# A change to a kernel

A Trainium2 kernel in raw Bass. Each change is traced through the code before it is run; then its result is given, and at the end why.

## The inputs

From the reference program:

~~~python
D_MODEL = 1024
BATCH = 1
SEQ = 512
DEPTH = 2
MEM_LEN = 256
D_FF = 2816
CONV_CH = 256
CONV_W = 31
SC_CH = 256
SC_W = 3
N_HEADS = 8
HEAD_DIM = 64
ATT_W = N_HEADS * HEAD_DIM
IDX_HEADS = 4
IDX_DIM = 64
TOPK_MAX = 256
Q_BLOCK = 128
ROPE_THETA = 10000.0
XA_HEADS = 4
XA_DIM = D_MODEL // XA_HEADS
MIX_W = CONV_CH + SC_CH + ATT_W
SPLIT_SIZES = (CONV_CH, CONV_CH,
               SC_CH, SC_CH, SC_CH,
               ATT_W, ATT_W, ATT_W,
               IDX_HEADS * IDX_DIM, IDX_DIM, IDX_HEADS)
N_IN = sum(SPLIT_SIZES)
SPLIT_POINTS = tuple(int(v) for v in np.cumsum(SPLIT_SIZES)[:-1])
IDX_SCALE = (IDX_HEADS ** -0.5) * (IDX_DIM ** -0.5)
RET_HEADS = 4
RET_QK_DIM = 64
RET_V_DIM = 128
RET_CHUNK = 128
DIFF_HEADS = 4
DIFF_HEAD_DIM = 64
DIFF_V_DIM = 2 * DIFF_HEAD_DIM
FFN_HIDDEN = ((int(math.ceil(8 * D_MODEL / 3)) + 255) // 256) * 256
NORM_EPS = 1e-6
RET_Q_W = RET_HEADS * RET_QK_DIM
RET_V_W = RET_HEADS * RET_V_DIM
DIFF_V_W = DIFF_HEADS * DIFF_V_DIM
def setup_inputs(seed=0):
    out = dict(first_inputs(seed))
    for name, value in second_inputs(seed + 1).items():
        if name != "x":
            out[name + "_2"] = value
    return out
def setup_inputs(seed=0):
    import zlib
    import numpy as np
    out = dict(_drawn_inputs(seed))
    spreads = {}
    factors = {'ffn1_norm': 3.291,
     'conf_ln_g': 4.903,
     'conf_ln_b': 4.841,
     'xa_norm': 8.0,
     'mem_norm': 8.0,
     'ffn2_norm': 5.337,
     'final_norm': 3.314,
     'ret_norm_2': 17.005,
     'diff_norm_2': 12.894,
     'ffn_norm_2': 2.979,
     'final_norm_2': 8.119}
    for name, (base, spread) in spreads.items():
        noise = np.random.default_rng([zlib.crc32(name.encode()), seed]).standard_normal(out[name].shape)
        drawn = base * np.exp(spread * noise) if base else spread * noise
        out[name] = __import__('jax').numpy.asarray(drawn.astype(out[name].dtype))
    for name, factor in factors.items():
        out[name] = (out[name] * factor).astype(out[name].dtype)
    return out
~~~

## The kernel

This version passes the check below. Parts that the changes do not touch are left out, as marked.

~~~python
import math
from contextlib import ExitStack, contextmanager, nullcontext
import numpy as np
import concourse.bass as bass
from concourse import mybir
F32 = mybir.dt.float32
F32R = mybir.dt.float32r
I32 = mybir.dt.int32
ACT = mybir.ActivationFunctionType
ALU = mybir.AluOpType
AX_X = mybir.AxisListType.X
P = 128
S = 512
D = 1024
F = 2816
KT = D // P
NQ = S // P
MEM = 256
RING = 4
CH = KT * P
HC = CH // 2
# ... lines 22 to 36 left out
C_ID, C_ONE, C_ROT, C_DIST, C_NEG, C_DEC, C_BIG, C_INV = 0, 128, 256, 384, 896, 1408, 1920, 2048
# ... lines 38 to 57 left out
F_GROUPS = [(0, 8), (8, 8), (16, 6)]
F_TILES = F // P
FAST = {0: 0, 3: 1, 4: 2, 7: 3, 9: 4, 11: 5}
FAST_PAIRS = 10
FAST_AT = [-4, 0, 4, 7]
def quick(q, g):
    return FAST[q] if q in FAST and (q or g) else None
S1, S3, S2, S4 = range(4)
# ... lines 66 to 70 left out
N_FFN = 2 * F_TILES + KT * len(F_GROUPS)
# ... lines 72 to 75 left out
O_WO = O_KV + 16
O_FFN2 = O_WO + 8
N_L1 = O_FFN2 + N_FFN
O2_OUT = 24
O2_FFN = O2_OUT + 8
N_L2 = O2_FFN + N_FFN
# ... lines 82 to 87 stand in the diff
ROPES, SCORES1, TRANS1, PV1, PVMM1 = 3, 32, 48, 12, 8
# ... lines 89 to 101 left out
def constants():
# ... lines 103 to 115 left out
    c[:, C_ONE:C_ONE + P] = 1.0
# ... lines 117 to 128 stand in the diff
    def done(self, eng, ins):
        ins.then_inc(self.sem, 1)
        self.k += 1
        eng.wait_ge(self.sem, self.base + self.k)
    @contextmanager
    def loop(self, eng, start, end, per):
        base, k = self.base, self.k
        with eng.Fori(start, end) as i:
            self.base = base + (i - start) * per
            yield i
            assert self.k == k + per, f"per should be {self.k - k}"
        self.base, self.k = base, k + per * (end - start)
def two_blocks(nc, A, out):
    ctx = ExitStack()
    with ctx:
        def sb(name, shape, dt=F32):
            return ctx.enter_context(nc.sbuf_tensor(name, shape, dt))
        def sem(name):
            return ctx.enter_context(nc.semaphore(name))
        x = sb("x", [P, KT * S])
        raw = sb("raw", [P, RING, CH])
        w_hi, w_lo = sb("w_hi", [P, RING, CH], F32R), sb("w_lo", [P, RING, CH], F32R)
# ... lines 151 to 185 left out
        def tile(t, k, n=1):
            if isinstance(k, int):
                return t[:, k * S:(k + n) * S]
            return t[:, bass.ds(k * S, n * S)]
# ... lines 190 to 203 left out
        w_sum = view(10752, 4 * HC)
# ... lines 205 to 247 left out
        ang, turns, cos_half, x_sq = view(9728, S), view(10752, S), view(11264, S), view(11776, NQ * D)
# ... lines 249 to 251 left out
        j_sq, j_sum = view(2048, 4096), view(6144, S)
# ... lines 253 to 272 left out
        raw_in = [sem(f"raw_in{i}") for i in range(RING)]
        setup_in, x_landed, mem_landed, stored = sem("setup_in"), [sem(f"x_landed{t}") for t in range(NQ)], sem("mem_landed"), sem("stored")
        j_squared, j_diag_set, j_bc, j_set, z_rounded = (sem(n) for n in ("j_squared", "j_diag_set", "j_bc", "j_set", "z_rounded"))
        y_scaled = [sem(f"y_scaled{t}") for t in range(NQ)]
# ... lines 277 to 282 stand in the diff
        t_src, t_made, t_rounded, t_split = sem("t_src"), sem("t_made"), sem("t_rounded"), sem("t_split")
        s_made, s_rounded, s_split = sem("s_made"), sem("s_rounded"), sem("s_split")
        w_mm, w_kept = sem("w_mm"), sem("w_kept")
        sq_sum, last_squared = sem("sq_sum"), sem("last_squared")
        stat_mm, stat_var, stat_inv, stat_diag, stat_bc, rstd_set = (
            sem(n) for n in ("stat_mm", "stat_var", "stat_inv", "stat_diag", "stat_bc", "rstd_set"))
# ... lines 289 to 317 left out
        chain_v, chain_a, chain_p = sem("chain_v"), sem("chain_a"), sem("chain_p")
# ... lines 319 to 329 stand in the diff
            def load_ffn(n, l, gate, up, down, ahead=0, fast=None):
                for g, (f0, fn) in enumerate(F_GROUPS):
                    for i in range(0 if f0 else ahead, fn // 2):
                        for j in range(4):
                            if j == 2 and fast is not None and (fast or g):
                                sp_e.wait_ge(s_made, i + 2 + FAST_PAIRS * fast + FAST_AT[g])
                            load(At(n + j, i), W[up if j % 2 else gate], l, 0, KT, (i * 2 + (f0 + j // 2)) * P)
                    n = n + 2 * fn
                    with sp_e.Fori(0, 2) as i:
                        for j in range(4):
                            if j == 2 and fast is not None:
                                sp_e.wait_ge(s_made, 2 + FAST_PAIRS * fast + FAST_AT[g + 1])
# ... lines 342 to 347 left out
            sp_e.dma_start(const[:, 0:2 * P], A["consts"][:, 0:2 * P]).then_inc(first_in, 16)
            sp_e.dma_start(par_in[0:2 * KT, 0:P], A["ffn1_norm"].rearrange("l (i c) -> (l i) c", c=P)).then_inc(first_in, 16)
            for t in range(NQ):
                sp_e.dma_start(x_in[:, t * D:(t + 1) * D], A["x"][0, t * P:(t + 1) * P, :]).then_inc(x_landed[t], 16)
# ... lines 352 to 374 left out
            for l in range(2):
                n = L1_AT[l]
                load_ffn(n, l, "ffn1_w_gate", "ffn1_w_up", "ffn1_w_down", ahead=1 - l, fast=FAST.get(4 * l))
                for c in range(N_IN1):
                    first, width = IN1[c if c < C_V else C_V + swapped(n + O_MIX + c, c - C_V)]
                    load(At(n + O_MIX + c), W["w_in"], l, 0, KT, first, width)
                    if c == 9:
                        sp_e.wait_ge(roped, ROPES * l + 1)
                        sp_e.dma_start(k_idx[64:P, :], k_idx[0:64, :]).then_inc(k_low, 16)
                load_plain(n + O_OUT, l, "w_out", 8)
                sp_e.wait_ge(o_ready, PV1 * l + 4)
# ... lines 386 to 398 left out
            for t in (0, 2, 1, 3):
                sp_e.wait_ge(y_scaled[t], 1)
                sp_e.dma_start(out[0, t * P:(t + 1) * P, :], y_out[:, t * D:(t + 1) * D]).then_inc(stored, 16)
            sp_e.wait_ge(stored, 16 * NQ)
        @block.tensor
        def _(pe):
            mm = nc.tensor.matmul
            def chunk(p, rhs_hi, rhs_lo, kn=KT, last=None, n=S, ks=None, order=None, to=None, after=None):
# ... lines 407 to 413 stand in the diff
                        pe.wait_ge(taken, after + RING + 1)
                s = p.slot
                for k in ks:
                    if last is not None and k >= kn - 2:
                        pe.wait_ge(last[0], last[1] - (kn - 1 - k))
# ... lines 419 to 426 left out
            def stat(q):
                pe.wait_ge(sq_sum, 8 * q - (q == 12))
# ... lines 429 to 442 left out
            def first_two(p, q, j, **kw):
                last = (u_ready, 8 * q + 8)
# ... lines 445 to 458 left out
            def fast_pair(p, m, fast):
                p1 = p.plus(1)
# ... lines 461 to 463 left out
                def plain_w(slot, half):
                    return lambda k: tuple(w[:, slot, half * HC + k * P:half * HC + (k + 1) * P] for w in (w_hi, w_lo))
                def summed_w(j):
                    return lambda k: tuple(w[:, j * HC + k * P:j * HC + (k + 1) * P] for w in (sum_hi, sum_lo))
                def plain_u(half, tokens):
                    return lambda k: tuple(u[:, (4 * half + k) * S + tokens * HS:(4 * half + k) * S + (tokens + 1) * HS]
# ... lines 470 to 476 stand in the diff
                pe.wait_ge(t_split, T_COUNT * (fast + 1))
                pe.wait_ge(s_split, m + 2)
                product(m5, summed_w(S1), summed_u(T1)).then_inc(w_mm, 1)
# ... lines 480 to 486 stand in the diff
                if k >= 2:
# ... lines 488 to 491 left out
            def ffn(n, q, f, end=False):
                for g, (f0, fn) in enumerate(F_GROUPS):
                    if g == 0:
                        if not q:
                            for k in range(KT):
                                pe.wait_ge(u_ready, k + 1)
                                chunk(At(n), u_hi, u_lo, ks=range(k, k + 1))
                        for j in range(0 if q else 1, 4):
                            if not q:
                                pe.wait_ge(x_set, j + 1)
                            first_two(At(n + j), q, j)
                            if not q and j == 1:
                                pe.wait_ge(x_set, KT)
                                pe.wait_ge(par_in_set, 16 * 15)
                                for t in range(3):
                                    ins = nc.tensor.transpose(bank[6][:, t * P:(t + 1) * P], par_in[:, t * P:(t + 1) * P], ident)
                                ins.then_inc(par_tr, 1)
                            if not q and j == 2:
                                spread(0)
                    with pe.Fori(1 if g == 0 else 0, fn // 2) as i:
                        for j in range(4 if quick(q, g) is None else 2):
                            chunk(At(n + j, i), u_hi, u_lo)
                        if quick(q, g) is not None:
                            fast_pair(At(n + 2, i), i + (FAST_PAIRS * FAST[q] + FAST_AT[g]), FAST[q])
                    n = n + 2 * fn
                    pe.wait_ge(f_ready, F_TILES * f + f0 + fn - 2)
                    if end and g == len(F_GROUPS) - 1:
                        for k in range(KT):
                            chunk(At(n + k), h_hi, h_lo, kn=fn, last=(f_ready, F_TILES * f + (f0 + fn)) if k == 0 else None)
                            if k >= 2:
                                result_transpose(k - 2)
                        result_transpose(6)
                        stat(12)
                        result_transpose(7)
                        continue
                    with pe.Fori(0, 2) as i:
                        for j in range(4):
                            chunk(At(n + j, i), h_hi, h_lo, kn=fn,
                                  last=(f_ready, F_TILES * f + (f0 + fn)) if j == 0 else None)
                    n = n + 8
            def plain(at, chunks, hi, lo, n=S, last=None):
                if last is not None:
                    pe.wait_ge(last[0], last[1] - 2)
                    for j in range(4):
                        chunk(At(at + j), hi, lo, n=n, last=last if j == 0 else None)
                with pe.Fori(0 if last is None else 1, chunks // 4) as i:
                    for j in range(4):
                        chunk(At(at + j, i), hi, lo, n=n)
            def transposes(e, src, blocks, to, width=P):
                for j in range(blocks):
                    ins = nc.tensor.transpose(bank[to][:, j * P:(j + 1) * P], src[:, j * P:(j + 1) * P], ident)
# ... lines 543 to 549 stand in the diff
                    pe.wait_ge(taken, after + RING + 1)
                for t, o in zip(blocks, outs):
                    for k in range(KT):
                        u = slice(k * n + t * P, k * n + (t + 1) * P)
                        mm(o, hi[:, u], two_slots(w_hi, p, k), start=k == 0, stop=False)
                        mm(o, hi[:, u], two_slots(w_lo, p, k), start=False, stop=False)
# ... lines 556 to 579 left out
            for l in range(2):
# ... lines 581 to 609 left out
                s0, t0 = SCORES1 * l, TRANS1 * l
# ... lines 611 to 710 left out
                s0, t0 = SCORES1 * l + 16, TRANS1 * l + 32
# ... lines 712 to 742 left out
            for l in range(2):
# ... lines 744 to 746 left out
                s0, t0, pv0, o0 = 2 * SCORES1 + 16 * l, 2 * TRANS1 + 16 * l, 2 * PVMM1 + 16 * l, 2 * PV1 + 4 * l
# ... lines 748 to 884 left out
                ffn(L + O2_FFN, 9 + 2 * l, 4 + l, end=l == 1)
        @block.scalar
# ... lines 887 to 905 stand in the diff
            def source(q, k, gain):
                if q in FAST:
                    a(tile(sums, k), tile(x, k), ACT.Copy, scale=col(gain)).then_inc(t_src, 1)
            def ffn(n, q, f, gain, more=True, joint=False):
# ... lines 910 to 919 stand in the diff
                        q2, q3 = p.plus(2), p.plus(3)
                        act.wait_ge(t_split, T_COUNT * (fast + 1))
# ... lines 922 to 945 stand in the diff
                        a(tanh_t, gate_t, ACT.Tanh, scale=0.5).then_inc(f_tanh, 1)
                        if fast is not None:
# ... lines 948 to 950 left out
                        a(tile(h_hi, 0), gate_t, ACT.Copy).then_inc(f_rounded, 1)
# ... lines 952 to 954 left out
                    with act.Fori(1 if g == 0 else 0, fn // 2) as i:
                        if fast is None:
                            for jj in range(2):
                                pair(At(n + 2 * jj, i), i * 2 + (f0 + jj), i * 2 + jj)
                        else:
                            fast_pairs(At(n, i), i + (FAST_PAIRS * fast + FAST_AT[g]), i * 2 + f0, i * 2)
                    n = n + 2 * fn
                    end = g == len(F_GROUPS) - 1
                    if not (q or g):
# ... lines 964 to 970 stand in the diff
                            source(q + 1, k, gain + k)
                        if not (q or g) and k in (3, 4, 5, 6):
                            round_summed(q, T_ORDER[k - 3])
                        if end and joint:
# ... lines 975 to 981 stand in the diff
                    after = q + 1 if end else q + g
                    with out_turns(act, after if end or not after else None) as turn:
                        for i in (turn if (end or not after) and after in FAST else [turn]):
# ... lines 985 to 987 left out
            def plain_finish(n, q, gain):
                with out_turns(act, q) as turn:
                    for i in (turn if q in FAST else [turn]):
                        for j in range(4):
                            step(At(n + j, i))
                            act.wait_ge(taken, At(n + j, i).no + RING + 1)
                            finish(q, i * 4 + j, i * 4 + (gain + j))
                            source(q, i * 4 + j, i * 4 + (gain + j))
            def values_stored(v0, n, c, dst, scales, to=None, more=True):
                p = At(n - c % 2)
                if c % 2:
                    act.wait_ge(tiles, p.no + 2)
                else:
                    act.wait_ge(v_mm, v0 + c // 2 + 1)
                for t in (2,) if c % 2 else (0, 1):
                    at = t * S + c // 2 * 2 * P
                    a(dst[:, at:at + 2 * P], block_at(p, t, to), ACT.Copy, scale=scales[:, t:t + 1]).then_inc(v_set, 1)
# ... lines 1005 to 1007 left out
            def keep_x(k):
                act.wait_ge(u_ready, k + 1)
                a(tile(x, k), bank[X_BANK[k]][:, :], ACT.Copy).then_inc(x_set, 1)
            round_weights(At(0), 0)
            act.wait_ge(par_set, 1)
            for k in range(KT):
                act.wait_ge(x_tr, k + 1)
                a(tile(u_hi, k), bank[X_BANK[k]][:, :], ACT.Copy, scale=col(G_FFN1 + k)).then_inc(u_rounded, 1)
# ... lines 1016 to 1020 left out
            round_weights(At(2), 0)
# ... lines 1022 to 1025 left out
                a(x_sq[:, t * D:(t + 1) * D], x_in[:, t * D:(t + 1) * D], ACT.Square, accum_out=var[:, t:t + 1]).then_inc(x_squared, 1)
# ... lines 1027 to 1033 stand in the diff
            a(sin_t[:, :], cos_t[:, :], ACT.Sin, scale=0.5)
            a(cos_half, cos_t[:, :], ACT.Sin, scale=0.5, bias=half_pi).then_inc(tab_sin, 1)
            for l in range(2):
                L = L1_AT[l]
                turned = from_slot(L + O_OUT)
                ffn(L, 4 * l, 2 * l, G_MIX + 8 * l)
                n0, q, r0 = L + O_MIX, 4 * l + 1, ROPES * l
                def mask_of(t):
                    act.wait_ge(topped, 3 * l + t)
                    a(work[t], work[t], ACT.Relu, scale=1e-8, bias=big).then_inc(masked, 1)
                for c in range(C_V2 + 1):
# ... lines 1045 to 1056 left out
                    if 0 <= p < C_AV:
                        act.wait_ge(idx_sined, C_AV * l + p + 1)
                        for h in range(4 if p else 2):
                            at, to = 32 * h, 32 * (h ^ 1)
                            act.dma_start(idx_halves[p][to:to + 32, :], y_buf[p % 2][at:at + 32, :]).then_inc(idx_changed[p], 16)
                    if C_Q <= p < C_V:
# ... lines 1063 to 1067 left out
                        for h in range(4):
                            at, to = 32 * h, 32 * (h ^ 1)
# ... lines 1070 to 1096 left out
                s0, t0 = SCORES1 * l, TRANS1 * l
# ... lines 1098 to 1170 left out
                s0, t0 = SCORES1 * l + 16, TRANS1 * l + 32
# ... lines 1172 to 1195 left out
            for l in range(2):
# ... lines 1197 to 1199 left out
                s0, t0, pv0, o0 = 2 * SCORES1 + 16 * l, 2 * TRANS1 + 16 * l, 2 * PVMM1 + 16 * l, 2 * PV1 + 4 * l
# ... lines 1201 to 1206 left out
                def squares(src, junk, sums, e):
                    for t in range(NQ):
                        ins = a(junk[:, t * P:(t + 1) * P], src[:, t * P:(t + 1) * P], ACT.Square, accum_out=sums[:, t:t + 1])
                    ins.then_inc(e, 1)
# ... lines 1211 to 1234 left out
                for c in range(24):
# ... lines 1236 to 1245 left out
                    if c in VALUES2:
                        k = VALUES2.index(c)
                        values_stored(v0 + k // 4 * 2, L + c, k % 4, dv_t if k < 4 else rv_t, token_scale,
                                      to=turned[0:2] if c >= 12 else turned[2:4], more=False)
# ... lines 1250 to 1297 left out
        def _(v):
            tt, ts, stt = nc.vector.tensor_tensor, nc.vector.tensor_scalar, nc.vector.scalar_tensor_tensor
            chain = Chain(chain_v)
            def rest_of_weights(p, ahead=RING):
                v.wait_ge(rounded, p.no + ahead + 1)
                tt(w_lo[:, p.slot, :], raw[:, p.slot, :], f32(w_hi[:, p.slot, :]), ALU.subtract).then_inc(split, 1)
# ... lines 1304 to 1349 left out
            def summed(q, j):
                t0 = T_COUNT * FAST[q]
                b11, b12, b22, b21 = t_sum
                if j == T1:
                    v.wait_ge(t_src, KT * (FAST[q] + 1))
# ... lines 1355 to 1364 left out
            def rest_of_summed(q, j):
                v.wait_ge(t_rounded, T_COUNT * FAST[q] + j + 1)
                stt(t_lo[:, j], t_sum[j], t_sign[j], f32(t_hi[:, j]), ALU.mult, ALU.subtract).then_inc(t_split, 1)
            def residual(p, k, factor):
                v.wait_ge(tiles, p.no + 1)
                stt(tile(x, k), bank[p.slot][:, :], factor, tile(x, k), ALU.mult, ALU.add).then_inc(taken, 1)
            def result(k):
                v.wait_ge(x_tr, 8 + k + 1)
# ... lines 1373 to 1378 stand in the diff
                        if f_at is not None:
                            v.wait_ge(f_ready, F_TILES * f + (f_at - 1) + 1)
                        v.wait_ge(tiles, p.no + 1)
                        tt(gate_t, bank[p.slot][:, :], rstd[:, :], ALU.mult).then_inc(taken, 1)
                    def up(p, f_at, h_at):
                        v.wait_ge(tiles, p.no + 1)
                        tt(up_t, bank[p.slot][:, :], rstd[:, :], ALU.mult).then_inc(taken, 1)
# ... lines 1386 to 1392 stand in the diff
                        v.wait_ge(w_kept, m + 1)
                        v.wait_ge(f_ready, F_TILES * f + f_at)
                        v.wait_ge(w_mm, m * 4 + 6)
                        tt(gate_t, bank[p.plus(1).slot][:, :], kept, ALU.add)
                        v.wait_ge(w_mm, m * 4 + 7)
                        chain.done(v, tt(part_2, bank[RING][:, 0:HS], kept[:, 0:HS], ALU.add))
                        chain.done(v, tt(gate_t[:, HS:S], gate_t[:, HS:S], part_2, ALU.add))
                        tt(gate_t, gate_t, rstd[:, :], ALU.mult).then_inc(taken, 1)
                    def fast_up(p, m, f_at, h_at):
# ... lines 1402 to 1405 left out
                        chain.done(v, stt(gate_t, tanh_t, 1.0, gate_t, ALU.add, ALU.mult))
                        tt(gate_t, gate_t, rstd[:, :], ALU.mult)
                        v.wait_ge(tiles, p.no + 1)
                        ins = stt(up_t[:, 0:HS], part_3, -1.0, bank[RING + 2][:, 0:HS], ALU.mult, ALU.subtract)
# ... lines 1410 to 1420 stand in the diff
                            for j in T_ORDER:
# ... lines 1422 to 1424 left out
                        up(At(n + 1), 0, 0)
# ... lines 1426 to 1432 stand in the diff
                        up(At(n + 3), 1, 1)
# ... lines 1434 to 1449 stand in the diff
                    end = g == len(F_GROUPS) - 1
# ... lines 1451 to 1458 stand in the diff
                            if k >= 3:
# ... lines 1460 to 1462 left out
                        continue
                    after = q + 1 if end else q + g
                    with out_turns(v, after if end or not after else None) as turn:
                        for i in (turn if (end or not after) and after in FAST else [turn]):
                            for j in range(4):
# ... lines 1468 to 1474 stand in the diff
                                        rest_of_summed(q, T_ORDER[k - 3])
                                    if k in (2, 3, 4, 5):
                                        summed(q, T_ORDER[k - 2])
                                if end:
# ... lines 1479 to 1491 left out
            v.sem_inc(split, RING)
            v.sem_inc(taken, RING)
            v.sem_inc(s_made, 2)
            v.sem_inc(s_split, 1)
            v.sem_inc(w_mm, 4)
# ... lines 1497 to 1543 left out
            for l in range(2):
# ... lines 1545 to 1609 left out
                for c in range(C_V2):
# ... lines 1611 to 1639 left out
                    if 3 <= p < 6:
                        for i in range(4 * p - 12, 4 * p - 8):
# ... lines 1642 to 1646 left out
                            base = work[t] if h else const[:, C_NEG + S - n:C_NEG + S]
# ... lines 1648 to 1658 left out
                s0, t0 = SCORES1 * l, TRANS1 * l
# ... lines 1660 to 1765 left out
                s0 = SCORES1 * l + 16
# ... lines 1767 to 1783 left out
            for l in range(2):
# ... lines 1785 to 1787 left out
                s0, t0, o0 = 2 * SCORES1 + 16 * l, 2 * TRANS1 + 16 * l, 2 * PV1 + 4 * l
# ... lines 1789 to 1815 left out
                def d_normalise(i):
                    b = i % 4
                    p0, p1 = d_s[b]
# ... lines 1819 to 1845 left out
                for c in range(24):
# ... lines 1847 to 1859 left out
                    elif c % 2:
                        k = VALUES2.index(c)
                        values_taken(v0 + k // 4 * 6, L + c, k % 4, dv_t if k < 4 else rv_t, token_scale,
                                     to=x_bank if c >= 12 else r_bank, more=False)
# ... lines 1864 to 1904 left out
            ts(var, bank[7][:, 0:NQ], 1.0 / D, EPS, ALU.mult, ALU.add).then_inc(stat_var, 1)
# ... lines 1906 to 1911 left out
        def _(pool):
            tt, ts = nc.gpsimd.tensor_tensor, nc.gpsimd.tensor_scalar
            chain = Chain(chain_p)
            def add_square(k):
                chain.done(pool, tt(square, tile(x, k), tile(x, k), ALU.mult))
                tt(sumsq, sumsq, square, ALU.add).then_inc(sq_sum, 1)
            def clear_sum():
                chain.done(pool, nc.gpsimd.memset(sumsq, 0.0))
# ... lines 1920 to 1932 stand in the diff
                        add_square(i * 4 + j)
                    pool.wait_ge(sq_sum, 8 * (q - 1) + 4 * i + 4)
            def norm_inv(q):
                pool.wait_ge(stat_var, q + 1)
# ... lines 1937 to 1964 stand in the diff
            nc.gpsimd.memset(big, BIG).then_inc(pool_set, 1)
            pool.wait_ge(pool_set, 3)
            norm_inv(0)
# ... lines 1968 to 1975 stand in the diff
                    ins = nc.gpsimd.memset(a_pad[i][:, 0:PAD], 0.0)
                ins.then_inc(pads, 1)
                for c in range(4, N_IN1):
                    for n in taps_at(c):
                        if n < 2:
                            continue
# ... lines 1982 to 1984 left out
                        tt(conv[n % 2], conv[n % 2], tap_t[n % 4], ALU.add).then_inc(tap_added, 1)
# ... lines 1986 to 2000 left out
                squares(L + O_OUT, 4 * l + 2)
                norm_inv(4 * l + 2)
                pool.wait_ge(mem_sq, 2 * l + 2)
                chain.done(pool, ts(mem_var, mem_var, 1.0 / D, EPS, ALU.mult, ALU.add))
# ... lines 2005 to 2012 stand in the diff
                turned = from_slot(L + O2_OUT)
# ... lines 2014 to 2022 left out
                    power(d_var, slice(4 * h, 4 * h + 4), d_var_set, 4 * l + h + 1, d_inv_set)
# ... lines 2024 to 2041 stand in the diff
# ... lines 2042 to 2046 left out
# ... lines 2047 to 2053 stand in the diff
           for name, a in arrays.items()}
# ... lines 2055 to 2058 left out
~~~

## The check

Each version is built for the chip and then run in the instruction-level simulator with its race detector on. The run must end, and the outputs must be finite and agree with the reference within bounds. A version can fail by a data race, a semaphore race, a deadlock, NaN or inf, wrong values, a read of memory that it has not written, or a refusal by the build. The simulator fills memory that was never written with NaN and refuses most reads of bytes that still belong to an earlier tile. The race detector takes semaphore waits and drains, with what follows from them, as order. Queue order serves between TensorE's matmuls and transposes, except in the row-tile case below; on another engine it does not order a compute instruction's write after an earlier compute instruction's read, whatever the distance. It also counts as data races, when nothing orders them, two engines on one PSUM bank and 32-partition quadrant, reads included; two matmuls from different row tiles of one tiling mode into one bank and quadrant; and two Pool instructions in which different Q7 cores both read or both write the same 16 partitions, the cores being counted from each operand's start partition. A wait on an engine's compute instruction covers its earlier compute instructions. Most reads of SBUF or PSUM bytes last written under another tensor's name are refused, padding included.

## Change 1, to the kernel above

~~~diff
--- before.py
+++ after.py
@@ -82,6 +82,7 @@
 L1_AT = [0, N_L1]
 FREE = -1
 L2_AT = [2 * N_L1, 2 * N_L1 + N_L2]
+N_ALL = L2_AT[1] + N_L2
 assert all((n + c) % RING < 3 for n in L2_AT for c in D_V + R_V)
 LAG = 3
 OUT_ORDER = [2, 3, 4, 5, 6, 0, 1, 7]
@@ -117,12 +118,18 @@
     return c
 class At:
     def __init__(self, base, i=0):
+        if isinstance(i, int):
+            base, i = base + RING * i, 0
         self.base, self.i = base, i
         self.slot, self.no, self.turn = base % RING, base + 4 * i, base // RING + i
     def plus(self, c):
         return At(self.base + c, self.i)
 def swapped(n, c):
     return c if (n - c % 2) % RING < 3 else c ^ 1
+FFN_AT = [0, O_FFN2, N_L1, N_L1 + O_FFN2, L2_AT[0] + O2_FFN, L2_AT[1] + O2_FFN]
+LOW = [c for n in FFN_AT for c in range(n + RING, n + N_FFN + RING) if c < N_ALL]
+def low_count(c):
+    return sum(b <= c and b % RING == c % RING for b in LOW)
 class Chain:
     def __init__(self, sem):
         self.sem, self.base, self.k = sem, 0, 0
@@ -277,6 +284,7 @@
         first_in, par_in_set, x_squared = sem("first_in"), sem("par_in_set"), sem("x_squared")
         rounded = sem("rounded")
         split = sem("split")
+        low_in = [sem(f"low_in{i}") for i in range(RING)]
         tiles = sem("tiles")
         taken = sem("taken")
         u_rounded, u_ready = sem("u_rounded"), sem("u_ready")
@@ -319,11 +327,17 @@
         W = {n: A[n].rearrange("l (k p) n -> l p k n", p=P) for n in (
             "ffn1_w_gate", "ffn1_w_up", "ffn1_w_down", "w_in", "w_out", "xa_wq", "xa_wkv", "xa_wo",
             "ffn2_w_gate", "ffn2_w_up", "ffn2_w_down", "w_in_2", "w_out_2", "w_gate_2", "w_up_2", "w_down_2")}
+        def wait_split(eng, p):
+            if p.base + (0 if isinstance(p.i, int) else RING) in LOW:
+                eng.wait_ge(low_in[p.slot], (low_count(p.base) + p.i) * 16)
+            else:
+                eng.wait_ge(split, p.no + RING + 1)
         block = ctx.enter_context(nc.Block())
         @block.sync
         def _(sp_e):
             def load(p, w, l, k0, kn, c, width=P):
-                sp_e.wait_ge(split, p.no + 1)
+                if p.base >= RING:
+                    wait_split(sp_e, p.plus(-RING))
                 dst = raw[:, p.slot, 0:kn * P].rearrange("p (k n) -> p k n", n=P)[:, :, 0:width]
                 cols = slice(c, c + width) if isinstance(c, int) else bass.ds(c, width)
                 sp_e.dma_start(dst, w[l, :, k0:k0 + kn, cols]).then_inc(raw_in[p.slot], 16)
@@ -407,7 +421,7 @@
                 order = order or range(kn)
                 ks = ks or order
                 if ks[0] == order[0]:
-                    pe.wait_ge(split, p.no + RING + 1)
+                    wait_split(pe, p)
                     if after is None:
                         pe.wait_ge(taken, p.no + 1)
                     elif after is not FREE:
@@ -470,7 +484,7 @@
                                            for u in (u_hi, u_lo))
                 def summed_u(j):
                     return lambda k: (t_hi[:, j, k, :], t_lo[:, j, k, :])
-                pe.wait_ge(split, p.no + RING + 1)
+                wait_split(pe, p)
                 pe.wait_ge(taken, p1.no + 1)
                 product(m1, plain_w(p.slot, 0), plain_u(0, 0))
                 product(m2, plain_w(p.slot, 1), plain_u(1, 0)).then_inc(tiles, 1)
@@ -480,7 +494,7 @@
                 product(m3, summed_w(S4), plain_u(1, 1)).then_inc(w_mm, 1)
                 product(m6, summed_w(S2), summed_u(T2)).then_inc(w_mm, 1)
                 product(m7, summed_w(S3), summed_u(T3)).then_inc(w_mm, 1)
-                pe.wait_ge(split, p1.no + RING + 1)
+                wait_split(pe, p1)
                 product(m4, plain_w(p1.slot, 1), summed_u(T4)).then_inc(tiles, 1)
             def result_transpose(k):
                 pe.wait_ge(z_rounded, k + 1)
@@ -543,7 +557,8 @@
                 ins.then_inc(e, 1)
             def values(p, hi, lo, blocks, outs, last, n=S, after=None):
                 if blocks[0] == 0:
-                    pe.wait_ge(split, p.no + RING + 2)
+                    wait_split(pe, p)
+                    wait_split(pe, p.plus(1))
                     if after is None:
                         pe.wait_ge(taken, p.no + 2)
                 if after is not None:
@@ -887,19 +902,22 @@
         def _(act):
             a = nc.scalar.activation
             chain = Chain(chain_a)
-            def round_weights(p, ahead=RING):
+            def round_weights(p, ahead=RING, negated=False):
                 act.wait_ge(raw_in[p.slot], (p.turn + (1 + ahead // 4)) * 16)
                 if ahead:
                     act.wait_ge(tiles, p.no + 1)
-                a(w_hi[:, p.slot, :], raw[:, p.slot, :], ACT.Copy).then_inc(rounded, 1)
+                ins = a(w_hi[:, p.slot, :], raw[:, p.slot, :], ACT.Copy)
+                if negated:
+                    ins = a(w_lo[:, p.slot, :], raw[:, p.slot, :], ACT.Copy, scale=-1.0)
+                ins.then_inc(rounded, 1)
             def finish(q, k, gain):
                 a(tile(u_hi, k), tile(x, k), ACT.Copy, scale=col(gain)).then_inc(u_rounded, 1)
             def keep_rstd(q):
                 act.wait_ge(stat_bc, q + 1)
                 a(rstd[:, :], bank[7][:, :], ACT.Copy).then_inc(rstd_set, 1)
-            def step(p, more=True):
+            def step(p, more=True, negated=False):
                 if more:
-                    round_weights(p)
+                    round_weights(p, negated=negated)
             def round_summed(q, j):
                 act.wait_ge(t_made, T_COUNT * FAST[q] + j + 1)
                 a(t_hi[:, j], t_sum[j], ACT.Copy, scale=t_sign[j]).then_inc(t_rounded, 1)
@@ -910,10 +928,10 @@
                 for g, (f0, fn) in enumerate(F_GROUPS):
                     fast = quick(q, g)
                     def pair(p, f_at, h_at):
-                        step(p)
+                        step(p, negated=True)
                         act.wait_ge(taken, p.no + RING + 1)
                         a(tanh_t, gate_t, ACT.Tanh, scale=0.5).then_inc(f_tanh, 1)
-                        step(p.plus(1))
+                        step(p.plus(1), negated=True)
                         act.wait_ge(f_prod, F_TILES * f + f_at + 1)
                         a(tile(h_hi, h_at), gate_t, ACT.Copy).then_inc(f_rounded, 1)
                     def fast_pairs(p, m, f_at, h_at):
@@ -922,24 +940,24 @@
                         act.wait_ge(s_made, m + 3)
                         act.wait_ge(w_mm, m * 4 + 4)
                         a(sum_hi[:, :], w_sum, ACT.Copy).then_inc(s_rounded, 1)
-                        step(p)
+                        step(p, negated=True)
                         act.wait_ge(taken, p.no + RING + 1)
                         a(tanh_t, gate_t, ACT.Tanh, scale=0.5).then_inc(f_tanh, 1)
-                        step(p.plus(1))
+                        step(p.plus(1), negated=True)
                         act.wait_ge(f_prod, F_TILES * f + f_at + 1)
                         a(tile(h_hi, h_at), gate_t, ACT.Copy).then_inc(f_rounded, 1)
-                        step(q2)
+                        step(q2, negated=True)
                         act.wait_ge(w_mm, m * 4 + 5)
                         a(kept, bank[q2.slot][:, :], ACT.Copy).then_inc(w_kept, 1)
                         act.wait_ge(taken, q2.no + RING + 1)
                         a(tanh_t, gate_t, ACT.Tanh, scale=0.5).then_inc(f_tanh, 1)
-                        step(q3)
+                        step(q3, negated=True)
                         act.wait_ge(f_prod, F_TILES * f + f_at + 2)
                         a(tile(h_hi, h_at + 1), gate_t, ACT.Copy).then_inc(f_rounded, 1)
                     if g == 0:
                         if q:
-                            step(At(n))
-                        step(At(n + 1))
+                            step(At(n), negated=True)
+                        step(At(n + 1), negated=True)
                         if q:
                             keep_rstd(q)
                         act.wait_ge(taken, n + RING + 1)
@@ -964,7 +982,7 @@
                         for k in range(KT):
                             a(tile(sums, k), tile(x, k), ACT.Copy, scale=col(G_FFN1 + k)).then_inc(t_src, 1)
                     def down(p, k, more):
-                        step(p, more)
+                        step(p, more, negated=True)
                         if end:
                             act.wait_ge(taken, p.no + RING + 1)
                             finish(q + 1, k, gain + k)
@@ -975,7 +993,7 @@
                             a(tile(j_sq, k), tile(x, k), ACT.Square, scale=col(G_FINAL + k)).then_inc(j_squared, 1)
                     if end and not more:
                         for k in range(KT):
-                            step(At(n + k), k < 4)
+                            step(At(n + k), k < 4, negated=True)
                             act.wait_ge(taken, n + k + RING + 1)
                             a(tile(z_in, k), tile(x, k), ACT.Copy, scale=col(gain + k)).then_inc(z_rounded, 1)
                         continue
@@ -1027,7 +1045,7 @@
             round_weights(At(3), 0)
             act.wait_ge(par_set, 2)
             a(lam_s, lam_s, ACT.Exp).then_inc(lam_exp, 1)
-            step(At(0))
+            step(At(0), negated=True)
             keep_rstd(0)
             act.wait_ge(tab_set, 1)
             act.wait_ge(pool_set, 4)
@@ -1373,6 +1391,7 @@
                 nc.vector.tensor_copy(y_out.rearrange("p (t d) -> p t d", t=NQ)[:, :, k * P:(k + 1) * P],
                                       bank[4 + k % 2][:, :].rearrange("p (t n) -> p t n", n=P)).then_inc(x_set, 1)
             def ffn(n, q, f, gain, factor, more=True):
+                v.sem_inc(split, N_FFN)
                 for g, (f0, fn) in enumerate(F_GROUPS):
                     fast = quick(q, g)
                     def gate(p, f_at):
@@ -1386,7 +1405,6 @@
                         v.wait_ge(f_tanh, F_TILES * f + f_at + 1)
                         chain.done(v, stt(gate_t, tanh_t, 1.0, gate_t, ALU.add, ALU.mult))
                         tt(gate_t, gate_t, up_t, ALU.mult).then_inc(f_prod, 1)
-                        rest_of_weights(p)
                         v.wait_ge(f_rounded, F_TILES * f + f_at + 1)
                         rest(tile(h_hi, h_at), tile(h_lo, h_at), gate_t, 1.0, f_ready)
                     def fast_gate(p, m, f_at):
@@ -1410,11 +1428,9 @@
                         ins.then_inc(taken, 1)
                         v.wait_ge(taken, p.no + RING + 1)
                         tt(gate_t, gate_t, up_t, ALU.mult).then_inc(f_prod, 1)
-                        rest_of_weights(p)
                         v.wait_ge(f_rounded, F_TILES * f + f_at + 1)
                         rest(tile(h_hi, h_at), tile(h_lo, h_at), gate_t, 1.0, f_ready)
                     if g == 0:
-                        rest_of_weights(At(n))
                         if q:
                             norm_scale(q)
                         if fast is not None:
@@ -1426,7 +1442,6 @@
                         if fast is not None:
                             for j in T_ORDER:
                                 rest_of_summed(q, j)
-                        rest_of_weights(At(n + 2))
                         gate(At(n + 2), 1)
                         if not q:
                             tables()
@@ -1434,16 +1449,13 @@
                     with chain.loop(v, 1 if g == 0 else 0, fn // 2, 2 if fast is None else 5) as i:
                         if fast is None:
                             for jj in range(2):
-                                rest_of_weights(At(n + 2 * jj, i))
                                 gate(At(n + 2 * jj, i), i * 2 + (f0 + jj))
                                 up(At(n + 2 * jj + 1, i), i * 2 + (f0 + jj), i * 2 + jj)
                         else:
                             m = i + (FAST_PAIRS * fast + FAST_AT[g])
                             gate(At(n, i), i * 2 + f0)
                             rest_of_sums(m)
-                            rest_of_weights(At(n, i))
                             up(At(n + 1, i), i * 2 + f0, i * 2)
-                            rest_of_weights(At(n + 2, i))
                             fast_gate(At(n + 2, i), m, i * 2 + (f0 + 1))
                             fast_up(At(n + 3, i), m, i * 2 + (f0 + 1), i * 2 + 1)
                     n = n + 2 * fn
@@ -1451,8 +1463,6 @@
                     if end and not more:
                         for k in range(KT):
                             residual(At(n + k), k, factor)
-                            if k < 4:
-                                rest_of_weights(At(n + k))
                             if k == KT - 1:
                                 v.wait_ge(taken, n + k + RING + 1)
                                 tt(last_square, tile(x, k), tile(x, k), ALU.mult).then_inc(last_squared, 1)
@@ -1468,7 +1478,6 @@
                                 if not (q or g):
                                     v.wait_ge(t_src, i * 4 + j + 1)
                                 residual(At(n + j, i), i * 4 + j, factor)
-                                rest_of_weights(At(n + j, i))
                                 if not (q or g):
                                     k = i * 4 + j
                                     if k in (3, 4, 5, 6):
@@ -1920,13 +1929,8 @@
             def squares(n, q):
                 pool.wait_ge(taken, n + RING + 1)
                 clear_sum()
-                if q == 8:
-                    chain.done(pool, nc.gpsimd.memset(j_sum, 0.0))
-                with chain.loop(pool, 0, 2, 8 if q == 8 else 4) as i:
+                with chain.loop(pool, 0, 2, 4) as i:
                     for j in range(4):
-                        if q == 8:
-                            pool.wait_ge(j_squared, i * 4 + (j + 1))
-                            chain.done(pool, tt(j_sum, j_sum, tile(j_sq, i * 4 + j), ALU.add))
                         pool.wait_ge(taken, At(n + j, i).no + RING + 1)
                         if j:
                             pool.wait_ge(sq_sum, 8 * (q - 1) + 4 * i + (j - 1) + 1)
@@ -1937,28 +1941,80 @@
                 if q == 8:
                     chain.done(pool, tt(j_inv, j_var, minus_half[:, 0:NQ], ALU.pow))
                 tt(inv, var, minus_half[:, 0:NQ], ALU.pow).then_inc(stat_inv, 1)
-            def fast_sums(n, q):
-                fast = FAST[q]
-                pool.wait_ge(stat_diag, q + 1)
-                def part(j):
-                    return w_sum[:, j * HC:(j + 1) * HC]
+            def low(c):
+                pool.wait_ge(rounded, c + RING + 1)
+                nc.gpsimd.dma_start(w_lo[:, c % RING, :], raw[:, c % RING, :], accum_op=ALU.add).then_inc(low_in[c % RING], 16)
+            def part(j):
+                return w_sum[:, j * HC:(j + 1) * HC]
+            def halves_of(c):
+                s0, s1 = c % RING, (c + 1) % RING
+                return raw[:, s0, 0:HC], raw[:, s0, HC:CH], raw[:, s1, 0:HC], raw[:, s1, HC:CH]
+            def first_sums(c, m):
+                a11, a12, a21, a22 = halves_of(c)
+                pool.wait_ge(s_split, m + 1)
+                for each in (c, c + 1):
+                    pool.wait_ge(raw_in[each % RING], (each // RING + 1) * 16)
+                tt(part(S3), a11, a21, ALU.add)
+                chain.done(pool, tt(part(S1), a21, a22, ALU.add))
+            def second_sums(c, m):
+                a11, a12, a21, a22 = halves_of(c)
+                chain.done(pool, tt(part(S2), part(S1), a11, ALU.add))
+                tt(part(S4), part(S2), a12, ALU.add).then_inc(s_made, 1)
+            def ffn(n, q, to=None):
+                fast, at, turns = FAST.get(q), n, []
                 for g, (f0, fn) in enumerate(F_GROUPS):
-                    if quick(q, g) is None:
-                        n = n + 2 * fn + 8
+                    turns += [(g, i, at + 4 * i) for i in range(fn // 2)]
+                    at = at + 2 * fn + 8
+                pairs = [(c + 2, i + FAST_PAIRS * fast + FAST_AT[g]) for g, i, c in turns
+                         if quick(q, g) is not None and (g or i)] if fast is not None else []
+                if not q:
+                    low(n)
+                for g, (f0, fn) in enumerate(F_GROUPS):
+                    for i in range(fn // 2):
+                        c = n + 4 * i
+                        ahead = bool(pairs) and pairs[0][0] == c + 6
+                        if q or g or i:
+                            low(c)
+                        if ahead:
+                            if g == 0 and i == 0:
+                                pool.wait_ge(stat_diag, q + 1)
+                            first_sums(*pairs[0])
+                        low(c + 1)
+                        if ahead:
+                            second_sums(*pairs.pop(0))
+                        low(c + 2)
+                        low(c + 3)
+                    n = n + 2 * fn
+                    end = g == len(F_GROUPS) - 1
+                    if end and to is not None:
+                        squares_and_low(n, q, to)
                         continue
-                    with chain.loop(pool, 1 if g == 0 else 0, fn // 2, 2) as i:
-                        p, m = At(n + 2, i), i + (FAST_PAIRS * fast + FAST_AT[g])
-                        p1 = p.plus(1)
-                        a11, a12 = raw[:, p.slot, 0:HC], raw[:, p.slot, HC:CH]
-                        a21, a22 = raw[:, p1.slot, 0:HC], raw[:, p1.slot, HC:CH]
-                        pool.wait_ge(s_split, m + 1)
-                        pool.wait_ge(raw_in[p.slot], (p.turn + 1) * 16)
-                        pool.wait_ge(raw_in[p1.slot], (p1.turn + 1) * 16)
-                        tt(part(S3), a11, a21, ALU.add)
-                        chain.done(pool, tt(part(S1), a21, a22, ALU.add))
-                        chain.done(pool, tt(part(S2), part(S1), a11, ALU.add))
-                        tt(part(S4), part(S2), a12, ALU.add).then_inc(s_made, 1)
-                    n = n + 2 * fn + 8
+                    for k in range(8):
+                        low(n + k)
+                        if k == 4 and pairs and pairs[0][0] == n + 10:
+                            first_sums(*pairs[0])
+                            second_sums(*pairs.pop(0))
+                    n = n + 8
+                assert not pairs
+            def squares_and_low(n, q, to):
+                clears = n + RING + 1
+                pool.wait_ge(taken, clears)
+                clear_sum()
+                if to == 8:
+                    chain.done(pool, nc.gpsimd.memset(j_sum, 0.0))
+                last = to == 12
+                for k in range(KT):
+                    if not last or k < 4:
+                        low(n + k)
+                    if last and k == KT - 1:
+                        continue
+                    if to == 8:
+                        pool.wait_ge(j_squared, k + 1)
+                        chain.done(pool, tt(j_sum, j_sum, tile(j_sq, k), ALU.add))
+                    pool.wait_ge(taken, n + k + RING + 1)
+                    if k:
+                        pool.wait_ge(sq_sum, 8 * (to - 1) + k)
+                    add_square(k)
             nc.gpsimd.memset(par_in[:, 2 * P:3 * P], 0.0).then_inc(pool_set, 1)
             nc.gpsimd.memset(minus_half, -0.5).then_inc(pool_set, 1)
             nc.gpsimd.memset(half_pi, math.pi / 2).then_inc(pool_set, 1)
@@ -1968,8 +2024,7 @@
             for l in range(2):
                 L = L1_AT[l]
                 turned = from_slot(L + O_OUT)
-                fast_sums(L, 4 * l)
-                squares(L + N_FFN - 8, 4 * l + 1)
+                ffn(L, 4 * l, 4 * l + 1)
                 r0, n0 = ROPES * l, L + O_MIX
                 norm_inv(4 * l + 1)
                 for i in range(2):
@@ -2005,8 +2060,7 @@
                 tt(mem_inv, mem_var, minus_half[:, 0:2], ALU.pow).then_inc(mem_i, 1)
                 squares(L + O_WO, 4 * l + 3)
                 norm_inv(4 * l + 3)
-                fast_sums(L + O_FFN2, 4 * l + 3)
-                squares(L + O_FFN2 + N_FFN - 8, 4 * l + 4)
+                ffn(L + O_FFN2, 4 * l + 3, 4 * l + 4)
                 norm_inv(4 * l + 4)
             for l in range(2):
                 L = L2_AT[l]
@@ -2024,18 +2078,7 @@
                 power(r_var, slice(8, 16), r_var_set, 2 * l + 2, r_inv_set)
                 squares(L + O2_OUT, 9 + 2 * l)
                 norm_inv(9 + 2 * l)
-                fast_sums(L + O2_FFN, 9 + 2 * l)
-                if l:
-                    n = L + O2_FFN + N_FFN - 8
-                    pool.wait_ge(taken, n + RING + 1)
-                    clear_sum()
-                    for k in range(KT - 1):
-                        pool.wait_ge(taken, n + k + RING + 1)
-                        if k:
-                            pool.wait_ge(sq_sum, 8 * 11 + k)
-                        add_square(k)
-                else:
-                    squares(L + O2_FFN + N_FFN - 8, 10)
+                ffn(L + O2_FFN, 9 + 2 * l, 10 + 2 * l)
             norm_inv(12)
 INPUTS = [
     "x", "mem", "positions", "ffn1_norm", "ffn1_w_gate", "ffn1_w_up", "ffn1_w_down", "mix_norm", "w_in", "conf_dw",
@@ -2047,7 +2090,7 @@
 def kernel(**inputs):
     import concourse.bacc as bacc
     from concourse.bass_utils import run_bass_kernel_spmd as run
-    nc = bacc.Bacc("TRN2", target_bir_lowering=False, num_devices=1, dynamic_dma_scratch_size=256)
+    nc = bacc.Bacc("TRN2", target_bir_lowering=False, num_devices=1, dynamic_dma_scratch_size=512)
     arrays = {f"in_{name}": np.ascontiguousarray(inputs[name]) for name in INPUTS}
     arrays["in_consts"] = constants()
     aps = {name[3:]: nc.dram_tensor(name, a.shape, mybir.dt.from_np(a.dtype), kind="ExternalInput").ap()
~~~

### Trace

1. The hunks in order:
- Constants: `N_ALL`, `FFN_AT`, `LOW`, `low_count` and the folding of integer `i` in `At`.
- Semaphores: four `low_in`, counted in sixteens per slot.
- `wait_split` replaces direct waits on `split` in `load`, `chunk`, `fast_pair` and `values`.
- ScalarE: `round_weights(..., negated=True)` also writes `w_lo` with -raw. All FFN steps use it.
- VectorE: `v.sem_inc(split, N_FFN)` replaces every FFN `rest_of_weights`.
- Pool: `low` issues an accumulating DMA raw -> `w_lo`. `fast_sums` is split into `first_sums` and `second_sums`, and `squares_and_low` takes over the squares after each FFN.
- `dynamic_dma_scratch_size` goes from 256 to 512.

2. Set of chunks. `N_FFN` = 44 + 24 = 68. `step(p)` rounds chunk p+4, so an FFN at n negates n+4 to n+71. `LOW` holds `range(n + RING, n + N_FFN + RING)`, the same chunks. At n = 0 `low(0)` comes from `if not q`, and ScalarE's `step(At(0), negated=True)` stands before `ffn`. At the very end ScalarE steps only for k < 4, Pool lows only for k < 4, and `c < N_ALL` cuts the rest. The three sets agree.

3. Symbolic waits. PE's `Fori(1, 4)` at g = 0 uses base n+j. With n = O_FFN2, n+j is outside `LOW` but base+4 is inside, so `(low_count(base) + i) * 16` gives the first new DMA of that slot at i = 1 and the third at i = 3. In `plain` with `last`, the loop starts at 1; if base is in `LOW` but base+4 is not, `split` is chosen. In `load`, `plus(-RING)` shifts the base; the FFN's gate/up loads use a Python `i`, folded to a static base, so n..n+3 choose `split` and later ones `low_in`. The loads of the second layers are left out. A symbolic loop from chunk L there would miscount, but no printed line shows one.

4. Does one `low_in[slot]` ever count two DMAs in flight? `low` for chunk c+8 waits `rounded >= c + 4 + RING + 1`. That rounding waits `raw_in`, whose load waited `low_in` for chunk c+4 at its full multiple of 16. So the earlier accumulate has ended. This matches the Trainium skill's DMA page: only the full 16 means landed, and in-flight buffers need separate semaphores.

5. Accesses to `w_lo`. ScalarE waits `tiles >= p.no + 1`, so PE has finished chunk p in the slot. It writes `w_hi`, then `w_lo`, and only the second increments `rounded`; a wait on it covers both. Pool then issues the DMA, which reads -hi and adds raw. PE waits `low_in`. In `fast_pair`, p's slot is last read by `m2`, which increments `tiles`, and p1's by `m4`, which does likewise. Nothing else touches `w_lo` between read and write of the accumulate. After an FFN, VectorE writes `w_lo` again only after `rounded`, behind `raw_in`, behind the load's `low_in` wait.

6. Is the DMA legal and right in value? Accumulate and cast are both SWDGE-only, and the issuer is `nc.gpsimd`. raw minus hi has the same value as VectorE's subtract, as rounding is symmetric under `scale=-1.0`. Were raw cast before the add, lo would vanish. The Trainium skill does not say the order, so some risk stays. Growth in the scratch is small.

7. Raw reuse. For turn c, `first_sums` reads chunks c+6 and c+7 before `low(c + 1)`. Can Pool wait on itself? Past an FFN's first turn, load c+6 needs `low_in` of c+2, load c+7 that of c+3; both were issued before this turn. SP's `s_made` wait at j == 2 asks only for pairs before m. `s_split >= m + 1` needs `rest_of_sums(m-1)`, which needs the `s_made` for m-1, given a turn earlier. No cycle.

8. First and middle pairs by number. For q = 3, FAST = 1: the first pair is i = 1, m = 1 + 10 - 4 = 7. `s_split` holds 1 + 7 = 8 after m = 0..6, and the wait is 8. At the down stage k == 4, `low(n+4)` is chunk n+8, and `pairs[0][0] == n + 10` matches the next group's c+2. Loads n+10 and n+11 need lows n+2 and n+3, already issued. The last pair of g = 2 is m = 16, made in the turn before it; `assert not pairs` holds.

9. The `stat_diag` wait no longer occurs for q = 0, since `ahead` is false at g = 0, i = 0. `w_sum` overlaps `turns` and `cos_half`. The first pair is at k == 4 of the first down stage, after Pool waited `rounded` for chunk n+8. ScalarE's roundings there follow both `Sin` calls, and they wait for down tiles whose PE loop waited `f_ready` from VectorE after `tables()`. That closes the region.

10. Neighbours in the sums. S3 goes unchained, then `chain.done` on S1 covers it. S2 is chained before S4 reads it, and `s_made` rides on S4. `low(c+1)` between them waits only for a rounding whose ScalarE turn needs pair m-1.

11. `squares_and_low`: the wait for `taken` of chunk n comes before `low(n)`. Residual n needs chunk n, already low. With to = 8, `j_squared k+1` follows ScalarE's step k, whose raw load needs low k-4 or earlier. The old final `sq_sum` wait is gone; the next `clear_sum` follows `norm_inv`'s `stat_var`, which follows PE's stat over all squares. At to = 12, k = 7 is skipped and 88+k fits the counts.

12. `v.sem_inc(split, N_FFN)`. Count: before FFN n, `split` is RING + n + 4, then +68; where chunk n+72 waits for `split`, it needs n + 72 + 5, exactly one further `rest_of_weights`. But PE's waits for n..n+3 could be met by the lump increment if it overtook the last `tt(w_lo...)`. The Trainium skill's PSUM page warns that a trailing nop's increment may precede completion. Both increments come from VectorE in program order, and the check states that a wait on an engine's compute instruction covers its earlier compute instructions. Whether `sem_inc` counts as such an instruction is not printed, nor are the lines before the first FFN. This is a possible fault, not a certain one.

13. VectorE's chain counts: the removed `rest_of_weights` used no `chain.done`, so 2 and 5 stand. `chain.loop(pool, 0, 2, 4)` has four `add_square` chains. Both assertions hold.

14. Weighing: step 12 is the foremost doubt, then the cast order in step 6. Sets, counts, cycles and reuse all close. The riskiest new access is the accumulate into `w_lo`, closed by `pool.wait_ge(rounded, c + RING + 1)` before it and `low_in` after it. The forecast is that the version passes.

Verdict before the run: it passes the check (chance of passing: 60 in 100).

### Result

The version failed with a semaphore race.

~~~text
SemaphoreRace: SP (I-627) waits for semaphore $124 split >= 141, which can be met by DVE (I-22274) (incremented it to 141) and also by DVE (I-22277) (incremented it to 209): on hardware the wait may pass after either.
~~~

## Trying a fix

Step 12 found it: SP waits for `split >= 141`, the load wait for chunk 136 = O_FFN2 + 3 (O_FFN2 = 133). DVE's subtract I-22274 supplies 141; the unordered `v.sem_inc(split, N_FFN)`, I-22277, makes 209. The lump needs a wait at n + 2 * RING.

~~~diff
--- before.py
+++ after.py
@@ -1392,4 +1392,5 @@
                                       bank[4 + k % 2][:, :].rearrange("p (t n) -> p t n", n=P)).then_inc(x_set, 1)
             def ffn(n, q, f, gain, factor, more=True):
+                v.wait_ge(split, n + 2 * RING)
                 v.sem_inc(split, N_FFN)
                 for g, (f0, fn) in enumerate(F_GROUPS):
~~~

The wait counts every subtract before the FFN, 141 at n = 133, so the lump follows all the increments that waits up to 141 count. VectorE issued those subtracts earlier, so it should not block itself; later totals stay unchanged. The count before the first FFN rests on left-out lines. Symbolic waits in left-out second-layer loops and the accumulating DMA's cast order may still hide a fault. Chance of passing: 66 in 100.

The patched version passed the check.

The run confirms the patch: the check ends with values in bounds, though the patched version was not run on a chip. It cures the fault, because VectorE adds the lump after the subtracts' own increments have landed. It gives up only VectorE's freedom to add the lump before those subtracts end. `O_FFN2 = 133` rests on left-out lines (the offsets before `O_WO`); the printed code and the message together give 141 = n + 2 * RING, so n = 133. The wait for 141 stands before the load of chunk 140 = n + 7, not of chunk 136; chunk 136 = n + 3 is the one whose subtraction that wait counts last.

## Why change 1 failed

For a wait for at least a count, an increment that it did not count, and that could meet it in place of one still outstanding, is safe only when ordered after the wait or after the increments that it counted. Before the change each printed `split` increment after the opening `v.sem_inc(split, RING)` rode on a subtraction in `rest_of_weights`.

The Trainium skill's PSUM page classes sem ops as sequencer-only and says the sequencer waits only for dispatch of earlier instructions. A chip could therefore reload `raw` while VectorE still reads it.

The trace in hindsight. Step 12 reached the right pair and let it go. It leaned on program order and on a wait covering an engine's earlier instructions, a rule that does not cover a bare increment, and it had itself cited the warning about a trailing nop. It then said that the nature of `sem_inc` was not printed, although the same PSUM page lists sem ops as sequencer-only.

It named only PE's waits, while `load` also calls `wait_split(sp_e, p.plus(-RING))`. Step 3 had noted that shift and let n..n+3 choose `split`; for shifted bases this covers the loads of n+4 to n+7, the reported one among them, but it is false at n = `N_L1`, whose first four chunks are in `LOW` from the FFN before. Setting `.then_inc(split, 1)` on the subtraction beside `v.sem_inc(split, N_FFN)` showed the fault before the run: one increment short of the threshold, the lump alone clears it. Step 14 called this the foremost doubt and still forecast a pass.

The patched version keeps the accumulate that step 6 doubted, and its values passed in the simulator.

To carry over. When per-instruction increments are replaced by a bare lump `sem_inc`, check each wait whose count is reached without the lump: if the lump could meet it in place of an increment still outstanding, and is ordered neither after that wait nor after the increments that it counts, it is a race, even from one engine.
